# A change to a kernel

A Trainium2 kernel in raw Bass. Each change is traced through the code before it is run; then its result is given, and at the end why.

## The inputs

From the reference program:

~~~python
D_MODEL = 2048
BATCH = 1
SEQ = 256
DEPTH = 2
HEAD_DIM = 128
D_MIX = D_MODEL
N_HEADS_A = 10
N_HEADS_B = 6
N_HEADS_C = 8
N_HEADS_D = 8
IDX_HEADS = 16
IDX_DIM = 64
TOPK_MAX = 256
DILATED = ((128, 1), (512, 4), (2048, 16))
BLOCK = 128
ROPE_THETA = 10000.0
EPS = 1e-6
A_Q = N_HEADS_A * HEAD_DIM
IDX_Q = IDX_HEADS * IDX_DIM
B_W = N_HEADS_B * HEAD_DIM
C_W = N_HEADS_C * HEAD_DIM
D_W = N_HEADS_D * HEAD_DIM
SPLIT0 = (A_Q, HEAD_DIM, HEAD_DIM, IDX_Q, IDX_DIM, IDX_HEADS, B_W, B_W, B_W, D_MIX)
SPLIT1 = (C_W, C_W, C_W, D_W, D_W, D_W, N_HEADS_D, D_MIX)
IN0 = sum(SPLIT0)
IN1 = sum(SPLIT1)
F32 = jnp.float32
DEPTH_2 = 1
MIX_WIDTH = D_MODEL
NSA_HEADS = 8
NSA_KV_HEADS = 2
HEAD_DIM_2 = MIX_WIDTH // 2 // NSA_HEADS
NSA_WIDTH = NSA_HEADS * HEAD_DIM_2
GQA_GROUP = NSA_HEADS // NSA_KV_HEADS
KV_WIDTH = NSA_KV_HEADS * HEAD_DIM_2
ROPE_DIM = HEAD_DIM_2 // 4
ROPE_THETA_2 = 500000.0
CMP_LEN = 32
CMP_STRIDE = 16
CMP_HIDDEN = 2 * HEAD_DIM_2
SEL_LEN = 64
N_GATES = 3
def setup_inputs(seed=0):
    out = dict(first_inputs(seed))
    for name, value in second_inputs(seed + 1).items():
        if name != "x":
            out[name + "_2"] = value
    return out
def setup_inputs(seed=0):
    import zlib
    import numpy as np
    out = dict(_drawn_inputs(seed))
    spreads = {}
    factors = {'norm0': 3.512,
     'norm1': 4.839,
     'ff1_pre_g_2': 4.094,
     'ff1_post_g_2': 5.879,
     'mix_pre_g_2': 3.349,
     'mix_post_g_2': 13.265,
     'cmp_pos_k_2': 6.599,
     'nsa_gate_b_2': 46.309,
     'rg_b_a_2': 54.633,
     'rg_b_i_2': 40.988,
     'attn_out_g_2': 26.37,
     'rec_out_g_2': 26.669,
     'ff2_pre_g_2': 22.841,
     'ff2_post_g_2': 36.728,
     'ple_pre_g_2': 34.367,
     'ple_post_g_2': 25.248,
     'cmp_pos_v_2': 5.906,
     'conv_b_2': 4.946}
    for name, (base, spread) in spreads.items():
        noise = np.random.default_rng([zlib.crc32(name.encode()), seed]).standard_normal(out[name].shape)
        drawn = base * np.exp(spread * noise) if base else spread * noise
        out[name] = __import__('jax').numpy.asarray(drawn.astype(out[name].dtype))
    for name, factor in factors.items():
        out[name] = (out[name] * factor).astype(out[name].dtype)
    return out
~~~

## The kernel

This version passes the check below. Parts that the changes do not touch are left out, as marked.

~~~python
from contextlib import ExitStack
import numpy as np
import concourse.bass as bass
from concourse import mybir
F32 = mybir.dt.float32
F32R = mybir.dt.float32r
I32 = mybir.dt.int32
ACT = mybir.ActivationFunctionType
ALU = mybir.AluOpType
AX_X = mybir.AxisListType.X
P = 128
SEQ = 256
NT = SEQ // P
D = 2048
KC = D // P
BW = 512
# ... lines 17 to 21 left out
FB = DFF // BW
# ... lines 23 to 65 left out
def build(nc, t):
# ... lines 67 to 75 left out
    def in_turn(several, turns=None):
        first = len(blocks)
        blocks.extend((None,) + b for b in several)
        if turns is None:
            turns = [n for n, b in enumerate(several) for _ in b[3]]
        for n in turns:
            b = first + n
            units_of.setdefault(b, []).append(len(block_of))
            block_of[len(block_of)] = (b, len(units_of[b]) - 1)
        for b in range(first, len(blocks)):
            blocks[b] = (units_of[b][0],) + blocks[b][1:]
        return first
    def out_blocks(w):
        k = [(c, UC) for c in range(0, KC, UC)]
        first = in_turn([(w, 0, BW, k), (w, BW, BW, k)], [0, 1] * 4)
        plan(w, 2 * BW, [BW] * 2)
        return first
    def paired_blocks(w, c0):
        k = [(c, UC) for c in range(0, KC, UC)]
        for c in (c0, c0 + 2 * BW):
            in_turn([(w, c, BW, k), (w, c + BW, BW, k)], [0, 1] * 4)
    L0_QKV = plan(t["w_in0"], 0, [BW] * 2)
    paired_blocks(t["w_in0"], 2 * BW)
    plan(t["w_in0"], 6 * BW, [BW] * 3 + [G0 - 9 * BW])
    L0_GATE = plan(t["w_in0"], G0, [BW] * 4)
    L0_OUT = out_blocks(t["w_out0"])
    L1_QKV = plan(t["w_in1"], 0, [BW] * 2)
    paired_blocks(t["w_in1"], 2 * BW)
    L1_FORGET = plan(t["w_in1"], FL, [BW])
    L1_REST = plan(t["w_in1"], 6 * BW, [BW] * 6)
    L1_GATE = plan(t["w_in1"], FL + BW, [BW] * 2 + [260, 260])
    L1_OUT = out_blocks(t["w_out1"])
    FF1 = plan_other(12 * FB)
    def quarter(chunks):
        return [(k, UC) for k in chunks]
    MIX_COMPRESSED = plan(t["w_in_2"], ZKC, [BW])
    MIX_REC = plan(t["w_in_2"], ZG, [352])
    MIX_TOGETHER = in_turn([(t["w_in_2"], ZG + 352, 348, quarter(range(0, KC, UC))), (None, 0, 0, [None] * 4),
                            (t["w_in_2"], ZG + 700, 348, quarter(range(0, KC, UC))), (None, 0, 0, [None] * 4),
                            (t["w_in_2"], ZY, BW, quarter(range(0, KC, UC))),
                            (t["w_in_2"], ZY + BW, BW, quarter(range(0, KC, UC)))],
                           [n for c, z in ((1, 0), (1, 2), (3, 4), (3, 5)) for n in (z, z, c) * 2])
    CMP = (MIX_TOGETHER + 1, MIX_TOGETHER + 3)
    MIX_Q = plan(t["w_in_2"], ZQ, [BW])
    MIX_WINDOW = plan(t["w_in_2"], ZKW, [BW])
    MIX_SELECTED = plan(t["w_in_2"], ZKS, [BW])
    MIX_Q2 = in_turn([(t["w_in_2"], ZQ + BW, BW, quarter((8, 12, 0, 4)))])
    OUT_PART = in_turn([(t["w_out_2"], 2 * BW, BW, quarter((8, 12)))])
    MIX_OUT = in_turn([(t["w_out_2"], c * BW, BW, quarter((8, 12, 0, 4))) for c in range(2)], [0, 0, 1, 1, 0, 0, 1, 1])
    in_turn([(t["w_out_2"], 2 * BW, BW, [(k, 2) for k in (0, 2, 4, 6)]),
             (t["w_out_2"], 3 * BW, BW, quarter((12, 0)) + [(8, 2), (10, 2)] + quarter((4,)))],
            [0, 0, 1, 0, 0, 1, 1, 1, 1])
    PROJ_AT_MIX = plan(t["w_ple_proj_2"], 2 * BW, [BW], 2)
    FF2 = plan_other(12 * FB)
    PROJ_AT_FF = plan(t["w_ple_proj_2"], 0, [BW] * 2, 2)
    PLE_GATE = plan(t["w_ple_gate_2"], 0, [BW] * 4)
    PROJ_LAST = plan(t["w_ple_proj_2"], 3 * BW, [BW], 2)
    KEPT = {PROJ_AT_FF: 0, PROJ_AT_FF + 1: 1, PROJ_AT_MIX: 2}
    N_UNITS = len(block_of)
    first_unit = [b[0] for b in blocks]
    TOGETHER = first_unit[MIX_TOGETHER]
    end_unit = [units_of[b][-1] + 1 for b in range(len(blocks))]
    SUMMED, SUMMED_FIRST, SUMMED_LAST = [0, 1, 2, 3], [1, 2, 3], [0, 1, 2, 3]
    SUMMED_PAIRED = ([1, 2], [0, 1, 2])
    PAIRED = [L0_QKV + 2, L1_QKV + 2]
    SETS_PAIRED = sum(len(pairs) for pairs in SUMMED_PAIRED)
    NS = len(SUMMED)
    NS_ALL = len(SUMMED_FIRST) + NS * (FB - 3) + len(SUMMED_LAST)
    DOUBLE = 3
    GROUPS = [(p, 0) for p in SUMMED] + [(DOUBLE, 1)]
# ... lines 146 to 151 stand in the diff
    pair_of, drains_before, drains = {}, {}, [0, 0]
    for b in range(len(blocks)):
        if b not in (FF1, FF2):
            beside_compressions = MIX_TOGETHER < b < MIX_Q and b not in CMP
            pair_of[b] = pair_of[MIX_TOGETHER] if beside_compressions else sum(drains) % 2
            drains_before[b] = drains[pair_of[b]]
            drains[pair_of[b]] += 1
    turned_before, gained_before, n_turned, n_gained = {}, {}, 0, 0
    for name, steps, normed in (("n0", 8, True), ("y0", 8, False), ("n1", 8, True), ("y1", 8, False),
                                ("ff1", 8, True), ("h1", 2 * FB, False), ("mix", 8, True), ("attn", 4, True), ("p", 2, False),
                                ("ff2", 8, True), ("h2", 2 * FB, False), ("ple", 8, True)):
        turned_before[name], gained_before[name] = n_turned, n_gained
        n_turned += steps
        n_gained += steps if normed else 0
    with ExitStack() as ctx:
        def sb(name, shape, dt=F32):
            return ctx.enter_context(nc.sbuf_tensor(name, shape, dt))
        def sem(name):
            return ctx.enter_context(nc.semaphore(name))
        res = sb("res", [P, NT, D])
        with nc.sbuf_tensor("w_lo", [P, RAW, UNIT], F32R) as w_lo:
            pass
        raw = sb("raw", [P, RAW, UNIT])
        w_hi = sb("w_hi", [P, RAW, UNIT], F32R)
        x_hi = sb("x_hi", [P, KC, SEQ], F32R)
        x_lo = sb("x_lo", [P, KC, SEQ], F32R)
        ident = sb("ident", [P, P])
        ones = sb("ones", [P, P])
        causal = sb("causal", [P, 3 * P])
        with ExitStack() as masks_space:
            half_xs_hi = masks_space.enter_context(nc.sbuf_tensor("half_xs_hi", [P, 4, P], F32R))
            half_xs_lo = masks_space.enter_context(nc.sbuf_tensor("half_xs_lo", [P, 4, P], F32R))
            with nc.sbuf_tensor("half_xs_low", [P, P], F32) as half_xs_low:
                pass
        with ExitStack() as masks_space:
            masks_space.enter_context(nc.sbuf_tensor("ahead_of_half_xs", [P, 4 * P], F32))
            half_xs = masks_space.enter_context(nc.sbuf_tensor("half_xs", [P, 4, P], F32))
        other_mask = sb("other_mask", [P, 3 * P])
        upto = sb("upto", [P, NT, SEQ])
        rope128 = sb("rope128", [P, 2, NT, 64])
        rope64 = sb("rope64", [P, 2, NT, 32])
        cols = sb("cols", [P, 256])
        st = sb("st", [P, 448])
        cmp_ok = sb("cmp_ok", [P, 8 * NT * NCMP])
        position = sb("position", [P, 16], I32)[:, 0:NT]
        with ExitStack() as parts_space:
            parts_space.enter_context(nc.sbuf_tensor("ahead_of_sums", [P, 6144], F32))
            ws_lo = parts_space.enter_context(nc.sbuf_tensor("ws_lo", [P, 3, BW], F32R))
            ws_hi = parts_space.enter_context(nc.sbuf_tensor("ws_hi", [P, 3, BW], F32R))
            parts_space.enter_context(nc.sbuf_tensor("up_to_third", [P, 1024], F32))
            xs_third = parts_space.enter_context(nc.sbuf_tensor("xs_third", [P, 1, 4, P], F32R))
            parts_space.enter_context(nc.sbuf_tensor("up_to_fourth", [P, 1024], F32))
            xs_fourth = parts_space.enter_context(nc.sbuf_tensor("xs_fourth", [P, 1, 4, P], F32R))
            other_ws_lo = parts_space.enter_context(nc.sbuf_tensor("other_ws_lo", [P, 3, BW], F32R))
            other_ws_hi = parts_space.enter_context(nc.sbuf_tensor("other_ws_hi", [P, 3, BW], F32R))
            xs_first = parts_space.enter_context(nc.sbuf_tensor("xs_first", [P, 2, 4, P], F32R))
        with ExitStack() as paired_space:
            paired_space.enter_context(nc.sbuf_tensor("ahead_of_paired_sums", [P, 3072], F32))
            paired_ws_lo = paired_space.enter_context(nc.sbuf_tensor("paired_ws_lo", [P, 3, BW], F32R))
            paired_ws_hi = paired_space.enter_context(nc.sbuf_tensor("paired_ws_hi", [P, 3, BW], F32R))
            paired_space.enter_context(nc.sbuf_tensor("up_to_paired_xs", [P, 5128], F32))
            paired_xs_hi = paired_space.enter_context(nc.sbuf_tensor("paired_xs_hi", [P, 3, 4, P], F32R))
        z = sb("z", [P, 2 * W1 + 48])
        with nc.sbuf_tensor("work", [P, 4096], F32) as work:
            pass
        with nc.sbuf_tensor("value_parts", [P, 32, 2, 32], F32R) as value_parts:
            pass
        with nc.sbuf_tensor("xs_lo", [P, 4, 4, P], F32R) as xs_lo:
# ... lines 220 to 265 left out
        output_rstd, first_rstd, next_factor, next_mean = (st[:, o:o + 2] for o in (30, 178, 180, 182))
        post_ssq, next_ssq, small = (st[:, o:o + 8].rearrange("p (t j) -> p t j", t=NT) for o in (336, 344, 184))
        tail_base, tail_root = st[:, 416:418], st[:, 418:420]
# ... lines 269 to 277 left out
        last_weighted = [z[:, o:o + 2 * BW].rearrange("p (t n) -> p t n", t=NT) for o in (0, 1024, 10752, 14336)]
# ... lines 279 to 335 left out
        root_ready, rstd_ready = sem("root_ready"), sem("rstd_ready")
# ... lines 337 to 350 left out
        res_updated, res_gained, first_squared = (
            sem(n) for n in ("res_updated", "res_gained", "first_squared"))
        first_tile_done, tail_added, tail_squared, tail_based, tail_rooted = (
            sem(n) for n in ("first_tile_done", "tail_added", "tail_squared", "tail_based", "tail_rooted"))
        ff_silu, hid_ready, added = (sem(n) for n in ("ff_silu", "hid_ready", "added"))
# ... lines 356 to 400 left out
        def place_of(b):
# ... lines 402 to 408 left out
            if b in KEPT:
                return last_weighted[KEPT[b]]
# ... lines 411 to 414 left out
            return res[:, :, c0:c0 + width]
# ... lines 416 to 526 left out
        keys_of = (slice(0, P), slice(P, 3 * P))
        @block.sync
        def _(sp):
            def load(u, j, dst, src, first=False):
                if not first:
                    sp.wait_ge(parts_used, u - (RAW - 1))
                sp.dma_start(dst, src).then_inc(raw_landed[j], 16)
            def slot(j, chunks, width):
                return raw[:, j, :].rearrange("p (k n) -> p k n", k=UC)[:, 0:chunks, 0:width]
            def load_block(b):
                u, w, c0, width, units = blocks[b]
                for g, (k0, n) in enumerate(units):
                    if b == L0_QKV:
                        c = slice(g * BW, (g + 1) * BW)
                        if g == 0:
                            sp.dma_start(res[:, 0, c], t["x"][:, 0, c]).then_inc(x_first_tile_landed, 16)
                            sp.dma_start(res[:, 1, c], t["x"][:, 1, c]).then_inc(x_landed[0], 16)
                        else:
                            sp.dma_start(res[:, :, c], t["x"][:, :, c]).then_inc(x_landed[g], 16)
                        if g == 0:
                            for k in range(UC):
                                sp.dma_start(slot(0, UC, width)[:, k], w[k * P:(k + 1) * P, c0:c0 + width]).then_inc(
# ... lines 549 to 566 left out
            def load_run(b, count):
                u, w, c0, width, units = blocks[b]
                def body(n, i, r):
                    for j, (k0, m) in enumerate(units):
                        load(n * 4 + (u + j), j, slot(j, m, width),
                             w[k0 * P:(k0 + m) * P, bass.ds(n * BW + c0, BW)].rearrange("(k p) n -> p k n", p=P))
                each(sp, count, body)
            def load_ff(b, no, gate, up, down, row):
                u0 = first_unit[b]
                def gate_up(u, i):
                    for m, w in enumerate((gate, up)):
# ... lines 578 to 580 left out
                def gate_and_up(u, i):
                    for j in range(4):
                        for m, w in enumerate((gate, up)):
                            slot_no = (2 * j + m) % RAW
                            load(u + (2 * j + m), slot_no, slot(slot_no, UC, BW),
                                 w[j * BW:(j + 1) * BW, bass.ds(i * BW, BW)].rearrange("(k p) n -> p k n", p=P))
                def down4(u, i):
                    for j in range(4):
                        load(u + j, j, slot(j, UC, BW),
                             down[bass.ds(i * BW, BW), j * BW:(j + 1) * BW].rearrange("(k p) n -> p k n", p=P))
                def load_half(u, j, h, src):
                    if h:
                        sp.wait_ge(parts_used, u - (RAW - 1))
                    else:
                        sp.wait_ge(firsts_used, first_halves_used(no, u0, u - RAW))
                    sp.dma_start(slot(j, UC, BW)[:, 2 * h:2 * h + 2],
                                 src.rearrange("(k p) n -> p k n", p=P)).then_inc((first_landed, raw_landed)[h][j], 16)
                def gate_and_up_halves(u, i):
                    for j in range(4):
                        by_unit, by_half = ((0, 0), (0, 1), (1, 0), (1, 1)), ((0, 0), (1, 0), (0, 1), (1, 1))
                        for m, h in by_half if j == DOUBLE else by_unit:
                            k = j * BW + h * BW // 2
                            load_half(u + (2 * j + m), (2 * j + m) % RAW, h,
                                      (gate, up)[m][k:k + BW // 2, bass.ds(i * BW, BW)])
                def down4_halves(u, i):
                    for j in range(4):
                        for h in range(2):
                            load_half(u + j, j, h, down[bass.ds(i * BW + h * BW // 2, BW // 2), j * BW:(j + 1) * BW])
                gate_up(u0, 0)
                gate_and_up(u0 + 8, 1)
                down4(u0 + 16, 0)
                with sp.Fori(0, FB - 2) as i:
                    gate_and_up_halves(i * 12 + (u0 + 20), i + 2)
                    down4_halves(i * 12 + (u0 + 28), i + 1)
                sp.wait_ge(ws_used, sums_before(no, 0) + NG_ALL)
                load_gain(row)
                down4(u0 + 12 * FB - 4, FB - 1)
            def load_gain(row):
                sp.dma_start(grow, t["rows"][row:row + 1, :].to_broadcast([P, D])).then_inc(grow_landed, 16)
            load_block(L0_QKV)
            load_block(L0_QKV + 1)
            load_units(first_unit[L0_QKV + 2], end_unit[L0_QKV + 8])
            load_block(L0_QKV + 9)
            for b in range(4):
                load_block(L0_GATE + b)
            load_units(first_unit[L0_OUT], end_unit[L0_OUT + 3])
            sp.wait_ge(group_gated, 4)
            sp.dma_start(other_mask[:], t["strict"]).then_inc(strict_landed, 16)
            load_units(first_unit[L1_QKV], end_unit[L1_QKV + 5])
            load_block(L1_FORGET)
            load_run(L1_REST, 6)
            for b in range(4):
                load_block(L1_GATE + b)
            load_units(first_unit[L1_OUT], first_unit[L1_OUT + 2])
            sp.wait_ge(group_gated, 8)
            load_gain(0)
            load_units(first_unit[L1_OUT + 2], end_unit[L1_OUT + 3])
            load_ff(FF1, 0, t["ff1_w_gate"], t["ff1_w_up"], t["ff1_w_down"], 1)
            load_units(first_unit[MIX_COMPRESSED], end_unit[CMP[0]] + 3)
            sp.wait_ge(parts_used, end_unit[CMP[0]])
            for m, name in enumerate(("rg_w_a", "rg_w_i")):
                sp.dma_start(rg[:, m], t[name].rearrange("b i j -> i b j")).then_inc(mix_landed, 16)
            load_units(end_unit[CMP[0]] + 3, first_unit[MIX_Q])
            for m, name in enumerate(("cmp_k_w2", "cmp_v_w2")):
                sp.dma_start(cmp_w2[:, m], t[name].rearrange("(k p) n -> p k n", p=P)).then_inc(cmp_landed, 16)
            load_units(first_unit[MIX_Q], first_unit[OUT_PART])
            sp.wait_ge(made["rec_out_squared"], 1)
            sp.dma_start(out_gain, t["rows"][2:3, :].to_broadcast([P, D])).then_inc(grow_landed, 16)
            load_units(first_unit[OUT_PART], first_unit[MIX_OUT] + 4)
            sp.wait_ge(made["rec_lo"], 2)
            sp.dma_start(p_in, t["p"]).then_inc(p_landed, 16)
            load_units(first_unit[MIX_OUT] + 4, first_unit[FF2])
            load_ff(FF2, 1, t["ff2_w_gate"], t["ff2_w_up"], t["ff2_w_down"], 3)
# ... lines 654 to 663 stand in the diff
        CONSTANTS = (("causal", causal), ("dilated", other_mask), ("upto", upto),
                     ("rope128", rope128), ("rope64", rope64), ("cmp_ok", cmp_ok),
                     ("positions", position))
        @block.gpsimd
        def _(pool):
            nc.gpsimd.memset(ones[:], 1.0).then_inc(made["const_made"], 1)
            pool.wait_ge(x_landed[3], 16)
            for name, tile in CONSTANTS:
                shape = tile[:]
                if name in ("upto",):
                    shape = shape.rearrange("p t n -> p (t n)")
                if name.startswith("rope"):
                    shape = shape.rearrange("p c t n -> p (c t n)")
                pool.dma_start(shape, t[name]).then_inc(const_landed, 16)
            pool.dma_start(forget_b, t["b_f1"].to_broadcast([P, 8])).then_inc(const_landed, 16)
            pool.dma_start(gate_bias, t["nsa_gate_b"].to_broadcast([P, 24])).then_inc(const_landed, 16)
            pool.wait_ge(group_gated, 8)
            nc.gpsimd.memset(out2, 0.0).then_inc(added, 2)
            pool.wait_ge(res_updated, 16)
            nc.gpsimd.memset(out2, 0.0).then_inc(added, 1)
            pool.wait_ge(hid_ready, 2 * FB)
# ... lines 685 to 690 stand in the diff
            at = [0]
            def unit(u, j, k0, n, width, bank, first, last, x=(x_hi, x_lo), half=None, low=None, mid=None, release=False):
                hi = w_hi[:, j, :].rearrange("p (k n) -> p k n", k=UC)
                lo = w_lo[:, j, :].rearrange("p (k n) -> p k n", k=UC)
                by_part = isinstance(u, int) and u < 2
                for c in range(n) if half is None else range(half * n // 2, (half + 1) * n // 2):
                    if mid and c == 1:
                        mid()
                    if by_part and c < n - 1:
                        pe.wait_ge(first_lo_ready, u * (UC - 1) + c + 1)
                    elif isinstance(u, int) and u in HALVED:
                        if c == 0:
                            pe.wait_ge(half_parts_ready, HALVED.index(u) + 1)
                        elif c == n // 2:
                            pe.wait_ge(parts_ready, u + 1)
                    elif by_part or c == 0:
                        pe.wait_ge(parts_ready, u + 1)
                    for tt in range(NT):
                        o = ps[:, bank + tt, 0:width]
                        s = slice(tt * P, (tt + 1) * P)
                        nc.tensor.matmul(o, x[0][:, k0 + c, s], hi[:, c, 0:width], start=first and c == 0, stop=False)
                        nc.tensor.matmul(o, x[0][:, k0 + c, s], lo[:, c, 0:width], start=False, stop=False)
                        if low is None:
                            m = nc.tensor.matmul(o, x[1][:, k0 + c, s], hi[:, c, 0:width], start=False,
                                                 stop=last and c == n - 1)
                    if release and c == n // 2 - 1:
                        m.then_inc(firsts_used, 1)
                if low is not None:
                    low()
                    for c in range(n):
                        for tt in range(NT):
                            m = nc.tensor.matmul(ps[:, bank + tt, 0:width], x[1][:, k0 + c, tt * P:(tt + 1) * P],
                                                 hi[:, c, 0:width], start=False, stop=last and c == n - 1)
                if half != 0:
                    m.then_inc(parts_used, 1)
            def unit_by_tile(u, j, k0, n, width, bank, first, last, x=(x_hi, x_lo), before=None, mid=None, low=None,
                             signal=False):
                pe.wait_ge(parts_ready, u + 1)
                hi = w_hi[:, j, :].rearrange("p (k n) -> p k n", k=UC)
                lo = w_lo[:, j, :].rearrange("p (k n) -> p k n", k=UC)
                for tt in range(NT):
                    if before:
                        before(tt)
                    o = ps[:, bank + tt, 0:width]
                    s = slice(tt * P, (tt + 1) * P)
                    for c in range(n):
                        if mid:
                            mid(tt, c)
                        nc.tensor.matmul(o, x[0][:, k0 + c, s], hi[:, c, 0:width], start=first and c == 0, stop=False)
                        nc.tensor.matmul(o, x[0][:, k0 + c, s], lo[:, c, 0:width], start=False, stop=False)
                    if low:
                        low(tt)
                    for c in range(n):
                        m = nc.tensor.matmul(o, x[1][:, k0 + c, s], hi[:, c, 0:width], start=False,
                                             stop=last and c == n - 1)
                    if signal and tt == 0:
                        m.then_inc(first_tile_done, 1)
                m.then_inc(parts_used, 1)
            def advance(n, x=(x_hi, x_lo), low=None, mid=None):
                for _ in range(n):
                    u = at[0]
                    b, place = block_of[u]
                    _, _, _, width, units = blocks[b]
                    if place == 0 and drains_before[b]:
                        pe.wait_ge(drained[pair_of[b]], drains_before[b])
                    unit(u, u % RAW, *units[place], width, 2 * pair_of[b], place == 0, place == len(units) - 1, x,
                         low=low, mid=mid)
                    at[0] += 1
# ... lines 759 to 808 left out
            def paired_run(b):
                n, no = PAIRED.index(b) * SETS_PAIRED, PAIRED.index(b)
                for m, pairs in enumerate(SUMMED_PAIRED):
# ... lines 812 to 837 left out
            def turn(name, s, chunks, r=None, gain=False):
# ... lines 839 to 844 left out
                for c, chunk in enumerate(chunks):
# ... lines 846 to 899 left out
            def of_res(tt, c):
                return res[:, tt, c * P:(c + 1) * P]
# ... lines 902 to 916 left out
            def logits(n):
# ... lines 918 to 931 left out
                for tt, keys in enumerate((P, SEQ)):
# ... lines 933 to 1107 left out
            for g in range(4):
                pe.wait_ge(idx_copied, g + 1)
                for tt, keys in enumerate((P, SEQ)):
                    for m in range(4):
                        half = slice(64 * (m % 2), 64 * (m % 2) + 64)
# ... lines 1113 to 1165 left out
            def feed_forward(b, no, hname):
# ... lines 1167 to 1223 left out
                def summed_block(u, i):
# ... lines 1225 to 1276 left out
                    pe.wait_ge(added, i * 4 + a0)
# ... lines 1278 to 1296 left out
                def down(u, i, last=None):
                    c = i + (shared_before(no) + 1)
                    for j in range(4):
# ... lines 1300 to 1303 left out
                        else:
                            pe.wait_ge(added, i * 4 + (a0 + j - 1))
# ... lines 1306 to 1315 left out
                def down_last(u):
                    pe.wait_ge(st_done, turned_before[hname] + 2 * FB)
                    for j in range(4):
                        if j == 0:
                            pe.wait_ge(gates_summed, FB - 2 + (shared_before(no) + 1))
                        else:
                            pe.wait_ge(added, 4 * (FB - 1) + a0 + (0, -1, 0, 2)[j])
# ... lines 1323 to 1326 left out
                def first_block_of_hidden():
# ... lines 1328 to 1330 left out
                    pe.wait_ge(added, a0 - 1)
                    unit(u, 0, 0, UC, BW, 2, True, False)
                    pe.wait_ge(hid_ready, h0 + 1)
                    pe.wait_ge(added, a0)
                    turn_hidden(0, 6)
                    unit(u + 1, 1, 0, UC, BW, 0, True, False)
                    for k, p in enumerate(SUMMED_FIRST):
# ... lines 1338 to 1340 left out
                def block_of_hidden(i, last=None):
                    u = i * 12 + (u0 + 8)
                    pe.wait_ge(ff_silu, i + (h0 + 1))
                    pe.wait_ge(added, i * 4 + (a0 - 1))
# ... lines 1345 to 1355 left out
            last_and_first_block("ff1", of_res, lambda s: pe.wait_ge(res_gained, s // 2 + 1), first_gate_unit(FF1))
            feed_forward(FF1, 0, "h1")
            def updated(no):
                return lambda s: pe.wait_ge(res_updated, 8 * no + s + 1)
# ... lines 1360 to 1399 left out
            for m, c0 in enumerate((ZKC, ZVC)):
# ... lines 1401 to 1474 left out
            def product_of_tile(u, x, tt):
# ... lines 1476 to 1480 left out
                s = slice(tt * P, (tt + 1) * P)
# ... lines 1482 to 1497 left out
        def _(act):
# ... lines 1499 to 1502 left out
            norms = [0]
            tails, sums = [0], [0]
# ... lines 1505 to 1602 left out
            def tail_root_of(tt, row, factor=1.0):
                link(nc.scalar.activation(scaled[:, tt, 0:BW], row, ACT.Square, scale=factor * D ** -0.5,
                                          accum_out=post_ssq[:, tt, 3:4]))
                if tt == 0:
                    tails[0] += 1
                    act.wait_ge(tail_based, tails[0])
                nc.scalar.activation(tail_root[:, tt:tt + 1], post_ssq[:, tt, 3:4], ACT.Sqrt,
                                     bias=tail_base[:, tt:tt + 1]).then_inc(tail_rooted, 1)
            def res_block(j):
                return [res[:, tt, j * BW:(j + 1) * BW] for tt in range(NT)]
# ... lines 1613 to 1623 left out
            def paired_run(b):
# ... lines 1625 to 1653 left out
                for m, pairs in enumerate(SUMMED_PAIRED):
# ... lines 1655 to 1672 left out
            def rms(src, n):
# ... lines 1674 to 1677 left out
                norms[0] += 1
            def res_norm(ready=None):
                def norm(g):
# ... lines 1681 to 1683 left out
                    if g == 3:
                        mean_of(next_ssq, 1.0 / D, EPS, root)
                        nc.scalar.activation(root, root, ACT.Sqrt).then_inc(root_ready, 1)
                        norms[0] += 1
                        act.wait_ge(rstd_ready, norms[0])
# ... lines 1689 to 1764 left out
            def copy_qk(n):
# ... lines 1766 to 1771 left out
                turned = slice(0, SEQ if keys_kept(n) else 2 * SEQ)
# ... lines 1773 to 1937 left out
            def last_gain(j):
                act.wait_ge(res_gained, j + 1)
# ... lines 1940 to 1944 left out
            def last_norm_and_ff1(g):
# ... lines 1946 to 1948 left out
                norms[0] += 1
                act.wait_ge(rstd_ready, norms[0])
                nc.scalar.activation(root, next_mean, ACT.Sqrt).then_inc(root_ready, 1)
                norms[0] += 1
                act.wait_ge(rstd_ready, norms[0])
            last_and_first_block("ff1", last_norm_and_ff1, last_gain)
            def feed_forward(b, no, hname):
# ... lines 1956 to 1975 left out
                def half_hi(u, p, m, h, i, ready):
                    j = 2 * p % RAW + m
                    landed(u + m, j, h, i)
                    c = slice(h * UNIT // 2, (h + 1) * UNIT // 2)
# ... lines 1980 to 2010 left out
                def x_sums_hi():
                    act.wait_ge(xs_made, 6 * (xs_before(no) + 1))
                    for k, (q0, q1, dst) in enumerate(xs_runs):
# ... lines 2014 to 2101 left out
                for j in range(3):
                    if j < 2:
                        split_next(at[0] - 1 + j)
                    act.wait_ge(added, added_before(no) + 4 * (FB - 1) + j + 1)
# ... lines 2106 to 2111 left out
            def updated_norm(no):
                return res_norm(lambda g: act.wait_ge(res_updated, 8 * no + 2 * g + 2))
# ... lines 2114 to 2233 left out
        def _(dve):
            at = [0]
            chain = [0]
            norms = [0]
            tails = [0]
# ... lines 2239 to 2266 left out
            def drain(b):
# ... lines 2268 to 2287 left out
                elif kind == "tanh" and b < PLE_GATE + 3:
                    dve.wait_ge(drained[pair_of[b]], drains_before[b] + 1)
                    j = b - PLE_GATE
                    c = slice(j * BW, (j + 1) * BW)
                    V.scalar_tensor_tensor(out2[:, :, c], place_of(b), 1.0, last_weighted[j], ALU.add,
# ... lines 2293 to 2295 left out
                    V.tensor_tensor(last_weighted[j], out2[:, :, c],
# ... lines 2297 to 2313 left out
            def paired_run(b):
# ... lines 2315 to 2339 left out
                def pair_lo(u, n, between=None):
                    j = u % RAW
                    low, high = slice(0, UNIT // 2), slice(UNIT // 2, UNIT)
# ... lines 2343 to 2358 left out
                    for k, c in enumerate((slice(0, 2), slice(2, 3))):
# ... lines 2360 to 2386 left out
                for m, pairs in enumerate(SUMMED_PAIRED):
# ... lines 2388 to 2404 left out
            def tail_sum(eps):
                tails[0] += 1
                dve.wait_ge(tail_squared, 3 * tails[0])
                link(V.tensor_reduce(tail_base, post_ssq[:, :, 0:3], AX_X, ALU.add))
                V.tensor_scalar(tail_base, tail_base, eps, None, ALU.add).then_inc(tail_based, 1)
            def tail_rstd(tt):
                dve.wait_ge(tail_rooted, 2 * (tails[0] - 1) + tt + 1)
                link(V.reciprocal(output_rstd[:, tt:tt + 1], tail_root[:, tt:tt + 1]))
            def reciprocal_root(dst=None):
                norms[0] += 1
                dve.wait_ge(root_ready, norms[0])
                if dst is not None:
                    V.reciprocal(dst, root).then_inc(rstd_ready, 1)
                    dve.wait_ge(rstd_ready, norms[0])
                    return
                link(V.reciprocal(rstd, root))
                V.tensor_scalar(half_rstd, rstd, 0.5, None, ALU.mult)
                V.scalar_tensor_tensor(half_square, rstd, 0.5, rstd, ALU.mult, ALU.mult).then_inc(rstd_ready, 1)
            def lo_group(name, g, gain=True, between=None):
# ... lines 2424 to 2434 left out
                for tt in range(NT):
                    dve.wait_ge(st_hi, turned_before[name] + 2 * g + tt + 1)
                    c = (slice(None), slice(g * UC, (g + 1) * UC), slice(tt * P, (tt + 1) * P))
                    V.tensor_tensor(x_lo[c], gained[:, tt] if gain else banks[tt], x_hi[c].bitcast(F32),
                                    ALU.subtract).then_inc(st_done, 1)
            def first_block(name, gain=True, norm=None, held=False, update=None):
                def ahead(g):
                    return (lambda: update(g)) if update and g < 4 else None
                if update:
                    update(0)
# ... lines 2445 to 2463 left out
            def lo_tile(name, g, tt):
                dve.wait_ge(st_hi, turned_before[name] + 2 * g + tt + 1)
                c = (slice(None), slice(g * UC, (g + 1) * UC), slice(tt * P, (tt + 1) * P))
                V.tensor_tensor(x_lo[c], gained[:, tt], x_hi[c].bitcast(F32), ALU.subtract).then_inc(st_done, 1)
            def tiled_first_block(name, update, norm, last, work_behind):
                first, second, third, fourth, fifth, sixth = work_behind
                last(0)
                tail_rstd(0)
                update(0, 0)
# ... lines 2473 to 2475 left out
                tail_rstd(1)
                update(0, 1)
# ... lines 2478 to 2480 left out
                update(1, 0)
                update(1, 1)
# ... lines 2483 to 2486 left out
                for g in range(4):
                    if g < 3:
                        gain_tile(name, g + 1, 1)
                        for tt in range(NT):
                            lo_tile(name, g + 1, tt)
                            if g < 2:
                                (fifth, sixth)[g](tt)
                                update(g + 2, tt)
# ... lines 2495 to 2512 left out
            def add_output(src):
                def update(g, tt):
                    c = slice(g * BW, (g + 1) * BW)
                    V.scalar_tensor_tensor(res[:, tt, c], src(g)[:, tt], output_rstd[:, tt:tt + 1], res[:, tt, c],
                                           ALU.mult, ALU.add).then_inc(res_updated, 1)
                return update
# ... lines 2519 to 2558 left out
            def stick_sums(n):
# ... lines 2560 to 2562 left out
                for tt, (a, b) in enumerate(((0, P), (P, 3 * P))):
                    back = slice(b - 1, a - 1 if a else None, -1)
# ... lines 2565 to 2570 left out
            def write_out(n):
# ... lines 2572 to 2577 left out
                link(V.reciprocal(inv, total[:, n % 2, :]))
# ... lines 2579 to 2746 left out
            def compressed_probs():
# ... lines 2748 to 2750 left out
                link(V.reciprocal(cmp_sum, cmp_sum))
# ... lines 2752 to 2779 left out
            def y_lo(layer, g):
                for tt in range(NT):
                    s = 2 * g + tt
                    dve.wait_ge(st_hi, turned_before[f"y{layer}"] + s + 1)
                    c = (slice(None), slice(g * UC, (g + 1) * UC), slice(tt * P, (tt + 1) * P))
# ... lines 2785 to 2866 left out
            link(V.reciprocal(lam_s, lam_s))
# ... lines 2868 to 2881 left out
            def last_gain(j):
                dve.wait_ge(grow_landed, 16)
                dve.wait_ge(first_squared, j + 1)
                columns = res[:, :, j * BW:(j + 1) * BW]
                V.tensor_tensor(columns, columns, gain_row(j), ALU.mult).then_inc(res_gained, 1)
# ... lines 2887 to 2890 left out
            def last_norm_and_ff1():
                norms[0] += 1
                dve.wait_ge(root_ready, norms[0])
                link(V.reciprocal(first_rstd, root))
                link(V.tensor_tensor(next_factor, first_rstd, first_rstd, ALU.mult))
                link(V.tensor_tensor(next_mean, next_mean, next_factor, ALU.mult))
                V.tensor_scalar(next_mean, next_mean, EPS, None, ALU.add).then_inc(rstd_ready, 1)
                norms[0] += 1
                dve.wait_ge(root_ready, norms[0])
                link(V.reciprocal(next_factor, root))
                link(V.tensor_tensor(rstd, next_factor, first_rstd, ALU.mult))
                V.tensor_scalar(half_rstd, rstd, 0.5, None, ALU.mult)
                V.scalar_tensor_tensor(half_square, rstd, 0.5, rstd, ALU.mult, ALU.mult).then_inc(rstd_ready, 1)
            last_and_first_block("ff1", last_norm_and_ff1, last_gain)
            for tt in range(NT):
                i = V.tensor_scalar(res[:, tt, :], res[:, tt, :], first_rstd[:, tt:tt + 1], None, ALU.mult)
            i.then_inc(res_ready, 1)
            def feed_forward(b, no, hname):
# ... lines 2909 to 2997 left out
                def sums_lo(p, i, h=0):
                    n, place = group(i, p, h), sums_place(i, p, h)
                    dve.wait_ge(ws_made, n * 4 + 4)
                    for m, c in enumerate((slice(0, 2), slice(2, 3))):
# ... lines 3002 to 3004 left out
                def half_lo(p, m, h):
                    j, c = 2 * p % RAW + m, slice(h * UNIT // 2, (h + 1) * UNIT // 2)
# ... lines 3007 to 3064 left out
                def down_added(u, i, j):
# ... lines 3066 to 3068 left out
                    V.tensor_tensor(o, o, ps[:, bank:bank + 2, :], ALU.add).then_inc(added, 1)
# ... lines 3070 to 3072 left out
                dve.wait_ge(added, added_before(no))
# ... lines 3074 to 3135 left out
                def weighted(j, tiles=range(NT)):
                    for tt in tiles:
                        c = slice(j * BW, (j + 1) * BW)
# ... lines 3139 to 3178 left out
                for j in range(3):
# ... lines 3180 to 3182 left out
                    dve.wait_ge(added, added_before(no) + 4 * (FB - 1) + j + 1)
                    if j < 2:
                        weighted(j)
                def last(tt):
# ... lines 3187 to 3192 left out
                    if tt == 0:
                        tail_sum(4 * EPS)
                        weighted(2, (0,))
                def second_tile():
                    link(weighted(2, (1,)))
                def last_block(first):
                    def weigh(tt):
                        if tt:
                            dve.wait_ge(tail_added, 2 * no + 2)
                            link(weighted(3, (0 if first else 1,)))
# ... lines 3203 to 3220 left out
            for m, pos in enumerate((POSK, POSV)):
# ... lines 3222 to 3302 left out
            dve.wait_ge(made["rec_norm_root"], 1)
            link(V.reciprocal(r0[:, SEQ:2 * SEQ], r0[:, 0:SEQ]))
            until(first_unit[MIX_Q2])
            mixer_heads()
            for tt in range(NT):
                dve.wait_ge(made["attn_rooted"], tt + 1)
                V.reciprocal(attn_rstd[:, tt:tt + 1], attn_root[:, tt:tt + 1]).then_inc(made["attn_scaled"], 1)
            advance(1)
            def attention_gain(s):
                tt, g = s % 2, s // 2
                dve.wait_ge(st_turned, turned_before["attn"] + s + 1)
                if g:
                    dve.wait_ge(st_done, turned_before["attn"] + tt + 1)
                column = cols[:, GAIN["attn"] + g * UC:GAIN["attn"] + (g + 1) * UC]
                V.tensor_tensor(gained[:, tt], ps[:, attn_bank(s), :].rearrange("p (k n) -> p k n", k=UC),
                                column.unsqueeze(2).to_broadcast([P, UC, P]), ALU.mult).then_inc(st_gained, 1)
            for g in range(2):
                for tt in range(NT):
                    attention_gain(2 * g + tt)
                for tt in range(NT):
                    lo_tile("attn", g, tt)
                advance(1)
            until(first_unit[MIX_OUT + 3] + 1)
            for s in range(2):
                dve.wait_ge(st_hi, turned_before["p"] + s + 1)
                V.tensor_tensor(p_lo[:, :, s * P:(s + 1) * P],
                                ps[:, 6 + s, 0:2 * P].rearrange("p (k n) -> p k n", k=2),
                                p_hi[:, :, s * P:(s + 1) * P].bitcast(F32), ALU.subtract).then_inc(st_done, 1)
            until(end_unit[MIX_OUT + 3] - 1)
            tail_sum(EPS)
            at[0] += 1
            def last_outputs(tt):
                b = MIX_OUT + 3
                i = V.tensor_tensor(place_of(b)[:, tt], summed(b)[:, tt], out_gain[:, 3 * BW:4 * BW], ALU.mult)
                if tt == 0:
                    i.then_inc(made["outputs_weighted"], 1)
                    dve.wait_ge(made["outputs_weighted"], 1)
                else:
                    i.then_inc(drained[pair_of[b]], 1)
                    dve.wait_ge(drained[pair_of[b]], drains_before[b] + 1)
            def first_outputs(tt):
                if tt:
                    last_outputs(0)
            def second_outputs():
                last_outputs(1)
            def first_gate():
                split_next(at[0] + 1)
            def another():
                advance(1)
            tiled_first_block("ff2", add_output(lambda g: out2[:, :, g * BW:(g + 1) * BW]), reciprocal_root,
                              first_outputs, (first_gate, second_outputs, nothing, another, nothing, nothing))
            last, second_tile, last_block = feed_forward(FF2, 1, "h2")
            def second_projection():
                split_next(at[0] + 1)
            tiled_first_block("ple", ff_update, reciprocal_root, last,
                              (second_projection, another, second_tile, another) + last_block)
            advance(12)
            at[0] += 1
            tail_sum(4 * EPS)
            b = PROJ_LAST
            update = add_output(lambda g: last_weighted[g])
            def last_gated(tt):
                if tt == 0:
                    dve.wait_ge(first_tile_done, 4)
                else:
                    dve.wait_ge(parts_used, first_unit[b] + 1)
                dve.wait_ge(made["last_gate_tanh"], tt + 1)
                V.scalar_tensor_tensor(place_of(b)[:, tt], ple_gate[:, tt, 3 * BW:4 * BW], 1.0, summed(b)[:, tt],
# ... lines 3371 to 3384 stand in the diff
            "ff1_w_gate": "ff1_w_gate_2", "ff1_w_up": "ff1_w_up_2", "ff1_w_down": "ff1_w_down_2",
            "ff2_w_gate": "ff2_w_gate_2", "ff2_w_up": "ff2_w_up_2", "ff2_w_down": "ff2_w_down_2",
            "rg_w_a": "rg_w_a_2", "rg_w_i": "rg_w_i_2", "cmp_k_w1": "cmp_k_w1_2", "cmp_v_w1": "cmp_v_w1_2",
            "cmp_k_w2": "cmp_k_w2_2", "cmp_v_w2": "cmp_v_w2_2"}
def kernel(**inputs):
    import concourse.bacc as bacc
    from concourse.bass_utils import run_bass_kernel_spmd as run
    g = {n: np.asarray(a) for n, a in inputs.items()}
    arrays = {}
    for name, source in _WEIGHTS.items():
        a = g[source]
        arrays[name] = a.reshape(a.shape[1:]) if source[-2:] == "_2" else a
    def by_columns(v):
        return v.reshape(-1, P).T
    const = constants()
    arrays["x"] = g["x"].reshape(SEQ, D)
    arrays["p"] = g["p_2"].reshape(SEQ, -1)
    arrays["positions"] = g["positions_2"].reshape(NT, P).T.astype(np.int32)
    arrays["rows"] = np.stack([g["norm_f"], g["ff1_post_g_2"][0], g["mix_post_g_2"][0], g["ff2_post_g_2"][0],
                               g["ple_post_g_2"][0]])
    arrays["cols"] = np.concatenate(
        [by_columns(v) for v in (g["norm0"], g["norm1"], g["ff1_pre_g_2"][0], g["mix_pre_g_2"][0],
                                 g["attn_out_g_2"][0], g["rec_out_g_2"][0], g["ff2_pre_g_2"][0],
                                 g["ple_pre_g_2"][0])]
        + [by_columns(g["conv_w_2"][0][k]) for k in range(4)]
        + [by_columns(g[n][0]) for n in ("conv_b_2", "rg_b_a_2", "rg_b_i_2", "rg_lambda_2")]
        + [const.pop("inv"), g["cmp_pos_k_2"][0].T, g["cmp_pos_v_2"][0].T], axis=1)
    arrays["b_f1"] = g["b_f1"].reshape(1, 8)
    arrays["nsa_gate_b"] = g["nsa_gate_b_2"].reshape(1, 24)
    arrays.update(const)
    arrays = {n: np.ascontiguousarray(a) for n, a in arrays.items()}
    nc = bacc.Bacc("TRN2", target_bir_lowering=False, num_devices=1)
    t = {n: nc.dram_tensor(f"in_{n}", a.shape, mybir.dt.from_np(a.dtype), kind="ExternalInput").ap()
         for n, a in arrays.items()}
    t["out"] = nc.dram_tensor("result", (SEQ, D), F32, kind="ExternalOutput").ap()
    for n in ("x", "p", "out"):
        t[n] = t[n].rearrange("(t p) d -> p t d", p=P)
    build(nc, t)
    r = run(nc, [{f"in_{n}": a for n, a in arrays.items()}], core_ids=[0])
    return r.results[0]["result"].reshape(1, SEQ, D)
~~~

## The check

Each version is built for the chip and then run in the instruction-level simulator with its race detector on. The run must end, and the outputs must be finite and agree with the reference within bounds. A version can fail by a data race, a semaphore race, a deadlock, NaN or inf, wrong values, a read of memory that it has not written, or a refusal by the build. The simulator fills memory that was never written with NaN and refuses most reads of bytes that still belong to an earlier tile.

## Change 1, to the kernel above

~~~diff
--- before.py
+++ after.py
@@ -146,6 +146,7 @@
     NG = len(GROUPS)
     NG_ALL = len(SUMMED_FIRST) + NG * (FB - 2)
     HALF_LOADS = 12 * (FB - 2)
+    N_NORMS, GAINED = 6, 4
     HALVED = sorted({first_unit[L1_REST] + 3, first_unit[L1_REST + 4] + 3, first_unit[L1_OUT + 1], first_unit[L1_OUT + 3],
                      first_unit[MIX_OUT + 1], first_unit[MIX_OUT + 3]} | set(range(TOGETHER, end_unit[CMP[0]] + 4))
                     | set(range(first_unit[MIX_Q2], first_unit[MIX_OUT])))
@@ -654,10 +655,13 @@
             load_units(first_unit[PROJ_AT_FF], N_UNITS)
             sp.wait_ge(res_updated, 24 + 3)
             sp.dma_start(t["out"][:, 0, 0:3 * BW], res[:, 0, 0:3 * BW]).then_inc(out_landed, 16)
-            sp.wait_ge(res_updated, 24 + 4)
+            sp.wait_ge(res_gained, GAINED + 1)
             sp.dma_start(t["out"][:, 0, 3 * BW:], res[:, 0, 3 * BW:]).then_inc(out_landed, 16)
-            for g in range(4):
-                sp.wait_ge(res_updated, 24 + 4 + g + 1)
+            for n, g in enumerate((1, 2, 0, 3)):
+                if g == 0:
+                    sp.wait_ge(res_gained, GAINED + 2)
+                else:
+                    sp.wait_ge(res_updated, 24 + 3 + g)
                 c = slice(g * BW, (g + 1) * BW)
                 sp.dma_start(t["out"][:, 1, c], res[:, 1, c]).then_inc(out_landed, 16)
             sp.wait_ge(out_landed, 96)
@@ -685,6 +689,11 @@
             for j in range(4):
                 pool.dma_start(ple_gain[j], t["rows"][4:5, j * BW:(j + 1) * BW].to_broadcast([P, BW])).then_inc(
                     ple_gain_landed, 16)
+            for tt, g in ((0, 3), (1, 0)):
+                pool.wait_ge(rstd_ready, N_NORMS + tt + 1)
+                c = slice(g * BW, (g + 1) * BW)
+                nc.gpsimd.scalar_tensor_tensor(res[:, tt, c], last_weighted[g][:, tt], output_rstd[:, tt:tt + 1],
+                                               res[:, tt, c], ALU.mult, ALU.add).then_inc(res_gained, 1)
         ALL_CONST = 16 * (len(CONSTANTS) + 2)
         @block.tensor
         def _(pe):
@@ -3371,14 +3380,18 @@
                                        ALU.add, ALU.mult).then_inc(tail_added, 1)
                 dve.wait_ge(tail_added, 4 + tt + 1)
                 link(V.tensor_tensor(last_weighted[3][:, tt], place_of(b)[:, tt], ple_gain[3], ALU.mult))
+            def last_rstd(tt):
+                dve.wait_ge(tail_rooted, 2 * (tails[0] - 1) + tt + 1)
+                V.reciprocal(output_rstd[:, tt:tt + 1], tail_root[:, tt:tt + 1]).then_inc(rstd_ready, 1)
+                dve.wait_ge(rstd_ready, N_NORMS + tt + 1)
             last_gated(0)
-            tail_rstd(0)
+            last_rstd(0)
             for g in range(3):
                 update(g, 0)
             last_gated(1)
-            update(3, 0)
-            tail_rstd(1)
-            for g in range(4):
+            last_rstd(1)
+            print("NORMS",norms[0]);
+            for g in range(1, 4):
                 update(g, 1)
 _WEIGHTS = {"w_in0": "w_in0", "w_out0": "w_out0", "w_in1": "w_in1", "w_out1": "w_out1", "w_in_2": "w_in_2",
             "w_out_2": "w_out_2", "w_ple_gate_2": "w_ple_gate_2", "w_ple_proj_2": "w_ple_proj_2",
~~~

### Trace

1. The hunks, in order.
 - Constants `N_NORMS, GAINED = 6, 4`. They are thresholds for semaphores `rstd_ready` and `res_gained`.
 - Sync: the store of `res[:, 0, 3*BW:]` waits `res_gained >= 5` instead of `res_updated >= 28`. The tile 1 stores go in order 1, 2, 0, 3, with `res_gained >= 6` for block 0 and `res_updated >= 24+3+g` for the others.
 - Pool: two added `scalar_tensor_tensor` instructions on `res[:, 0, block 3]` and `res[:, 1, block 0]`. Each waits `rstd_ready >= N_NORMS+tt+1` and increments `res_gained`.
 - Vector: `last_rstd(tt)` replaces `tail_rstd(tt)`, incrementing `rstd_ready` and waiting for `N_NORMS+tt+1`. `update(3,0)` and `update(1-block 0)` are removed. A `print` is added, active only at build.

2. Sync counts. Before the tail, `res_updated` stands at 24: updates of 8 for mix, 8 for ff2, 8 for ple. Vector now issues `update(0..2, 0)`, giving 25, 26, 27, then `update(1..3, 1)`, giving 28, 29, 30. The first store waits 27. Tile 1 stores wait 28 for g=1, 29 for g=2, 30 for g=3. These match the writes one by one. The stores total 2 + 4 = 6, so `out_landed` reaches 96 as the last wait asks.

3. `res_gained` base. `last_gain(j)` on Vector increments it once for each of the blocks; the ff1 blocks are j = 0..3, so 4. That agrees with `GAINED = 4`. The Tensor waits `s // 2 + 1` with s up to 7 ask at most 4. Pool then brings 5 and 6, in Pool's order. Those two increments sit behind a wait on `rstd_ready >= 7`; whether that puts them after the right work depends on the base of that semaphore.

4. Operands on Pool. `res`, `last_weighted[g]` (slices of `z`) and `output_rstd` (slice of `st`) are all SBUF fp32, so the rule that GpSimd cannot touch PSUM is kept. The shapes are [128, 512], [128, 1], [128, 512]. The Trainium skill does not say whether this opcode is refused on Pool. That stays a small open risk.

5. Base of `rstd_ready`: is it 6 when the tail starts? The increments in the printed Vector code:
 - `reciprocal_root` increments once per call, in both of its branches.
 - `last_norm_and_ff1` increments twice: after `next_mean` gets EPS and after `half_square`.
 - `tiled_first_block("ff2", ..., reciprocal_root, ...)` gives one.
 - `tiled_first_block("ple", ..., reciprocal_root, ...)` gives one.
 That is 4 printed. The table of normed turns names n0, n1, ff1, mix, attn, ff2, ple. Attention has its own pair, `attn_rooted` and `attn_scaled`. The norms of n0, n1 and mix remain; their calls are in left-out lines, but the Scalar side's `res_norm` does `norms[0] += 1; act.wait_ge(rstd_ready, norms[0])`, and `updated_norm(no)` is made from it with `8 * no`, which for no = 0 is the mix norm over `res_updated` 2..8. So mix takes one, and n0 and n1 need their root of the mean square of `res` in the same way.

6. Sum in order: n0 makes 1, n1 makes 2, the closing norm of the first model makes 3, ff1 makes 4, mix makes 5, ff2 makes 6, ple makes 7. If the left-out `rms` or the `dst` branch is used beyond these, the count is larger still. A base of 6 would require one of the pre-norms to skip the semaphore. The constant looks like a count that took ff1's pair as one. The calls for n0 and n1 are not printed, so this is strong rather than closed.

7. Following a base of 7. `pool.wait_ge(rstd_ready, 6 + 0 + 1)` is met by the increment of ple's `reciprocal_root`. Pool sits there after its `ple_gain` DMA issues, which depend only on earlier events. So Pool issues its tile 0 instruction, which reads `last_weighted[3][:, 0]` and `output_rstd[:, 0:1]`. Vector writes the first in `last_gated(0)` and the second in `last_rstd(0)`, many instructions later. Nothing orders the Pool read with these writes.

8. The second Pool wait is for 8, which is met by `last_rstd(0)`'s increment. Pool then reads `output_rstd[:, 1:2]`, while `last_rstd(1)` has yet to write it. Again unordered.

9. Vector itself under base 7: `dve.wait_ge(rstd_ready, 7)` in `last_rstd(0)` passes at once, since the value was already 7. `update(0, 0)` reads `output_rstd[:, 0:1]` right behind the reciprocal. The skill's page on VectorE says a per-partition scalar operand read straight after the op that made it, without a semaphore, comes back stale. The old `tail_rstd` used `link`, which waited properly. So this is a race on the same engine too, met on every schedule.

10. Would values or NaN come first? `res[:, 0, block 3]` could be updated with whatever `z` holds there, so values would be wrong; but the race detector is on and the accesses are unordered, so the race precedes the comparison. Deadlock would need a base below 6; with the largest reachable value of base + 2 and the largest wait 8, a base of 7 cannot hang. The store of block 3 would still go out orderly behind Pool's increment.

11. Had the base been 6, would the order hold? `last_gated(0)` links the write of `last_weighted[3][:, 0]` before `last_rstd(0)`, so 7 would cover both, and `last_weighted[0]` was written before. Pool and Vector touch disjoint columns of `res` per tile. So the scheme stands or falls with the constant.

12. Weighing: the printed norms point to seven increments before the tail against `N_NORMS = 6`. The forecast is unordered accesses to `output_rstd` and `last_weighted[3]`, reported as a data race. The remaining doubt is the unseen n0 and n1 calls and Pool's opcode support.

Verdict before the run: it fails with a data race (chance of passing: 17 in 100).

### Result

The version was refused by the build.

~~~text
ValueError: I-1080: Engine Pool is invalid for TensorScalarPtr instruction. Must be DVE. A scalar_tensor_tensor runs only on the Vector engine (DVE), and the compiler refuses the program. Use nc.vector.scalar_tensor_tensor
  line 3435, in kernel: build(nc, t)
  line 671, in build: @block.gpsimd
  line 695, in _: nc.gpsimd.scalar_tensor_tensor(res[:, tt, c], last_weighted[g][:, tt], output_rstd[:, tt:tt + 1],
~~~

## Trying a fix

The build stops at line 695. `nc.gpsimd.scalar_tensor_tensor`, added by the change, lowers to TensorScalarPtr, which Pool may not run. Step 4 had left this opcode open. A repair that keeps the work on Pool can make a product and then a sum, with a completion wait between them: two `tensor_tensor` instructions, with `output_rstd` broadcast, in place in `last_weighted`. Their four increments take `res_gained` from 4 to 8, so Sync must wait for 6 and 8. A second fault is likely hidden: by steps 5 to 8, `rstd_ready` probably stands at 7, so `N_NORMS = 6` would release Pool early. `res_updated` has a base of 24. Its value 25 comes from `update(0, 0)`, behind the linked `tail_rstd(0)` and `last_gated(0)`, and 28 comes from `update(1, 1)`, behind `tail_rstd(1)`. Waiting for these makes the norm count unnecessary.

~~~diff
--- before.py
+++ after.py
@@ -147,5 +147,5 @@
     NG_ALL = len(SUMMED_FIRST) + NG * (FB - 2)
     HALF_LOADS = 12 * (FB - 2)
-    N_NORMS, GAINED = 6, 4
+    GAINED = 4
     HALVED = sorted({first_unit[L1_REST] + 3, first_unit[L1_REST + 4] + 3, first_unit[L1_OUT + 1], first_unit[L1_OUT + 3],
                      first_unit[MIX_OUT + 1], first_unit[MIX_OUT + 3]} | set(range(TOGETHER, end_unit[CMP[0]] + 4))
@@ -656,9 +656,9 @@
             sp.wait_ge(res_updated, 24 + 3)
             sp.dma_start(t["out"][:, 0, 0:3 * BW], res[:, 0, 0:3 * BW]).then_inc(out_landed, 16)
-            sp.wait_ge(res_gained, GAINED + 1)
+            sp.wait_ge(res_gained, GAINED + 2)
             sp.dma_start(t["out"][:, 0, 3 * BW:], res[:, 0, 3 * BW:]).then_inc(out_landed, 16)
             for n, g in enumerate((1, 2, 0, 3)):
                 if g == 0:
-                    sp.wait_ge(res_gained, GAINED + 2)
+                    sp.wait_ge(res_gained, GAINED + 4)
                 else:
                     sp.wait_ge(res_updated, 24 + 3 + g)
@@ -691,8 +691,12 @@
                     ple_gain_landed, 16)
             for tt, g in ((0, 3), (1, 0)):
-                pool.wait_ge(rstd_ready, N_NORMS + tt + 1)
+                pool.wait_ge(res_updated, 24 + 3 * tt + 1)
                 c = slice(g * BW, (g + 1) * BW)
-                nc.gpsimd.scalar_tensor_tensor(res[:, tt, c], last_weighted[g][:, tt], output_rstd[:, tt:tt + 1],
-                                               res[:, tt, c], ALU.mult, ALU.add).then_inc(res_gained, 1)
+                nc.gpsimd.tensor_tensor(last_weighted[g][:, tt], last_weighted[g][:, tt],
+                                        output_rstd[:, tt:tt + 1].to_broadcast([P, BW]),
+                                        ALU.mult).then_inc(res_gained, 1)
+                pool.wait_ge(res_gained, GAINED + 2 * tt + 1)
+                nc.gpsimd.tensor_tensor(res[:, tt, c], last_weighted[g][:, tt], res[:, tt, c],
+                                        ALU.add).then_inc(res_gained, 1)
         ALL_CONST = 16 * (len(CONSTANTS) + 2)
         @block.tensor
@@ -3381,15 +3385,10 @@
                 dve.wait_ge(tail_added, 4 + tt + 1)
                 link(V.tensor_tensor(last_weighted[3][:, tt], place_of(b)[:, tt], ple_gain[3], ALU.mult))
-            def last_rstd(tt):
-                dve.wait_ge(tail_rooted, 2 * (tails[0] - 1) + tt + 1)
-                V.reciprocal(output_rstd[:, tt:tt + 1], tail_root[:, tt:tt + 1]).then_inc(rstd_ready, 1)
-                dve.wait_ge(rstd_ready, N_NORMS + tt + 1)
             last_gated(0)
-            last_rstd(0)
+            tail_rstd(0)
             for g in range(3):
                 update(g, 0)
             last_gated(1)
-            last_rstd(1)
-            print("NORMS",norms[0]);
+            tail_rstd(1)
             for g in range(1, 4):
                 update(g, 1)
~~~

Pool now issues only `tensor_tensor` on SBUF fp32 operands. Its waits for `res_updated` of 25 and 28 follow the linked writes of the operands. The sums make `res_gained` 6 and 8, as Sync asks. What remains open is the base of 4 for `res_gained`, the acceptance of a broadcast input on Pool, and a left-out reader of `last_weighted`. None of them looks likely to fail. Chance of passing: 84 in 100.

The patched version passed the check.

The run confirms that the build takes both `tensor_tensor` forms on Pool, the product with its broadcast input and the plain sum, and that the counts hold, though not on a chip. The patch cures the fault for the check and keeps both updates on Pool. Each Pool product now waits for one Vector update, `update(0, 0)` or `update(1, 1)`, whose result it does not read, so the order is stricter than the operands need. No run tested `N_NORMS = 6`.

## Why change 1 failed

The message gives the rule that decides the case: a fused `scalar_tensor_tensor` belongs to the Vector engine alone. Before the change, the same arithmetic for these two blocks stood in `add_output`, issued as `V.scalar_tensor_tensor`, so it was on the engine that the rule demands. The refusal comes while the Pool block is being constructed, before any wait or count can matter.

On a chip. The build refuses this version, so no program exists and nothing reaches a chip.

The trace in hindsight. Step 4 went wrong in its weighing. It checked memory, dtype and shape, and filed the question whether Pool takes this opcode as "a small open risk". Step 11 then said that the scheme "stands or falls with the constant", which is false: with the right constant the build would still refuse the call. Step 12 ranked a race above the refusal, although a refusal by the build comes before any race. The printed kernel issues `scalar_tensor_tensor` on `V`, and the change is the first printed place that puts it on Pool. That is a warning, though the rule itself comes from the message.

Steps 5 to 9 concern a second fault, which the refusal would mask. Step 6 counts seven increments of `rstd_ready` against `N_NORMS = 6`, which is likely but rests partly on left-out lines. The patched version no longer uses that count, so its passing neither proves nor refutes it. The race derived from it was never run, and "met on every schedule" in step 9 is unproved. The guess in step 6 about how the constant came to be 6 has no support in the code. Steps 2 and 3, on the bases of `res_updated` and `res_gained`, hold: the patched version relies on both.

To carry over. When a change moves an instruction to another engine, settle first whether that engine takes the opcode at all. A fused `scalar_tensor_tensor` on Pool is refused at the call, before any semaphore count is tested.
